# A change to a kernel

A Trainium2 kernel in Tile. Each change is traced through the code before it is run; then its result is given, and at the end why.

## The inputs

From the reference program:

~~~python
D_MODEL = 1024
BATCH = 1
SEQ = 1024
DEPTH = 1
M_HEADS = 4
M_HEAD_DIM = D_MODEL // M_HEADS
M_WIDTH = M_HEADS * M_HEAD_DIM
M_CONV = 4
M_CHUNK = 128
R_HEAD_DIM = 64
R_WIDTH = D_MODEL
R_HEADS = R_WIDTH // R_HEAD_DIM
R_DECAY_RANK = 64
R_AAA_RANK = 64
R_GATE_RANK = 128
R_GN_EPS = 64e-5
D_FF = 128 * ((8 * D_MODEL // 3 + 127) // 128)
LN_EPS = 1e-5
ALPHA = (2 * DEPTH) ** 0.25
BETA = (8 * DEPTH) ** -0.25
R_COLS = 3 * R_WIDTH + R_DECAY_RANK + R_AAA_RANK + R_GATE_RANK
W_IN_SPLITS = (M_WIDTH, M_WIDTH, M_WIDTH, M_WIDTH, M_HEADS, M_HEADS, R_COLS, D_MODEL, D_MODEL)
W_IN_COLS = 4 * M_WIDTH + 2 * M_HEADS + R_COLS + 2 * D_MODEL
R_SPLITS = (R_WIDTH, R_WIDTH, R_WIDTH, R_DECAY_RANK, R_AAA_RANK, R_GATE_RANK)
kernel_name = 'hybrid_mlstm_rwkv7_macaron_deepnorm'
_first_inputs = setup_inputs
_narrow_inputs = setup_inputs
~~~

The reference program's inputs, by name, type and shape:

~~~text
x: float32 [1, 1024, 1024]
ffn1_w_gate: float32 [1, 1024, 2816]
ffn1_w_up: float32 [1, 1024, 2816]
ffn1_w_down: float32 [1, 2816, 1024]
ln1_g: float32 [1, 1024]
ln1_b: float32 [1, 1024]
w_in: float32 [1, 1024, 9480]
m_conv_w: float32 [1, 4, 2048]
m_conv_b: float32 [1, 2048]
m_i_bias: float32 [1, 4]
m_f_bias: float32 [1, 4]
m_norm_g: float32 [1, 1024]
r_mu: float32 [1, 3328]
r_w0: float32 [1, 1024]
r_w2: float32 [1, 64, 1024]
r_a0: float32 [1, 1024]
r_a2: float32 [1, 64, 1024]
r_g2: float32 [1, 128, 1024]
r_k_k: float32 [1, 1024]
r_k_a: float32 [1, 1024]
r_r_k: float32 [1, 16, 64]
r_gn_g: float32 [1, 1024]
r_gn_b: float32 [1, 1024]
w_branch_a: float32 [1, 1024, 1024]
w_branch_b: float32 [1, 1024, 1024]
w_out: float32 [1, 1024, 1024]
ln2_g: float32 [1, 1024]
ln2_b: float32 [1, 1024]
ffn2_w_gate: float32 [1, 1024, 2816]
ffn2_w_up: float32 [1, 1024, 2816]
ffn2_w_down: float32 [1, 2816, 1024]
ln3_g: float32 [1, 1024]
ln3_b: float32 [1, 1024]
~~~

## The kernel

This version passes the check below. Parts that the changes do not touch are left out, as marked.

~~~python
import math
from contextlib import ExitStack, contextmanager
import concourse.bass as bass
import concourse.tile as tile
from concourse import mybir
from concourse.masks import make_identity
F32 = mybir.dt.float32
F32R = mybir.dt.float32r
I32 = mybir.dt.int32
AF = mybir.ActivationFunctionType
ALU = mybir.AluOpType
AX = mybir.AxisListType
PSUM = bass.MemoryType.PSUM
P = 128
T = 1024
D = 1024
NK = D // P
DFF = 2816
NF = DFF // P
ALPHA = 2.0 ** 0.25
LN_EPS = 1e-5
DECAY = math.exp(-0.5)
ALL = slice(None)
LOW = 100000
MAGIC = float(0x5F3759DF)
class Net:
    def __init__(self, ctx, tc, ins, out):
        self.ctx, self.tc, self.nc, self.I, self.out = ctx, tc, tc.nc, ins, out
        tp = lambda **kw: ctx.enter_context(tc.tile_pool(**kw))
        self.cp = tp(name="cp", bufs=1)
        self.gp = {}
        self.sp = self.rp = self.ep = self.wp = None
        self.pp = tp(name="pp", bufs=1, space=PSUM)
        self.dp = tp(name="dp", bufs=1, space=bass.MemoryType.DRAM)
        self.n = 0
    def nm(self, s):
# ... lines 37 to 43 stand in the diff
    def shared(self, name, tags):
        with self.pool(name) as p:
            self.gp.update((t, p) for t in tags)
# ... lines 47 to 53 stand in the diff
            yield
    def s(self, tag, shape, dt=F32, bufs=2):
        if tag in self.GLOBAL:
            return self.gp[tag].tile(shape, dt, tag=tag, bufs=self.GLOBAL[tag], name=self.nm(tag))
        return self.sp.tile(shape, dt, tag=tag, bufs=bufs, name=self.nm(tag))
    def unit(self, shape=(P, T), dt=F32, tag="u"):
        return self.s(tag, list(shape), dt, bufs=self.UB)
    def half(self, shape=(P, 512), tag="v"):
        return self.s(tag, list(shape), bufs={"v": self.VB, "h": 6, "pj": 4, "vv": 2, "bv": 3}[tag])
    def low(self):
        return self.tc.high_priority(offset=-LOW)
    def high(self, n):
        return self.tc.high_priority(offset=n)
    @contextmanager
    def phase(self, name, UB=1, VB=2, MT="v", side=None):
        self.UB, self.VB, self.MT = UB, VB, MT
        with self.pool(name, side) as self.sp:
            yield
    def ps(self, tag, shape=(P, 512)):
        return self.pp.tile(list(shape), F32, tag=tag, bufs={"a": 1, "g": 2, "b": 2, "c": 2, "d": 1}[tag],
                            name=self.nm("ps" + tag))
    def consts(self):
        nc = self.nc
        self.ident = self.cp.tile([P, P], F32, name="ident")
        make_identity(nc, self.ident)
    def consts2(self):
# ... lines 80 to 85 left out
        self.same = self.cp.tile([P, P], F32R, name="same")
# ... lines 87 to 90 left out
        for e in range(2):
            for sl in range(2):
                strict = sl == 1 - e
                for half in range(2):
                    r = self.smask[64 * half:64 * half + 64, e, 64 * sl:64 * sl + 64]
                    nc.gpsimd.affine_select(r, r, pattern=[[1, 64]], compare_op=ALU.is_gt if strict else ALU.is_ge,
                                            fill=0.0, base=0, channel_multiplier=-1)
    def split(self, src, hi, lo, hi_eng="act", lo_eng="pool"):
        nc = self.nc
        if hi_eng == "act":
            nc.scalar.copy(hi, src)
        else:
            nc.vector.tensor_copy(hi, src)
        eng = nc.gpsimd if lo_eng == "pool" else nc.vector
        eng.tensor_tensor(lo, src, hi.bitcast(F32), op=ALU.subtract)
    def load_w(self, w, c0, k0=0, nk=NK, cols=P, lo_eng="pool", alt=""):
        hl = [self.s("w" + alt, [P, nk, cols], F32R) for _ in range(2)]
        n = 512 // cols
        for k in range(0, nk, n):
            raw = self.s("raw" + alt, [P, n, cols])
            r0 = (k0 + k) * P
            self.nc.sync.dma_start(raw, w[r0:r0 + n * P, c0:c0 + cols].rearrange("(k p) c -> p k c", p=P))
            self.split(raw, *self.cut(hl, ALL, slice(k, k + n)), lo_eng=lo_eng)
        return hl
    def mm3(self, out, a, b, first, last, more=False):
        for i, (u, v) in enumerate(((0, 0), (0, 1), (1, 0))):
            self.nc.tensor.matmul(out, a[u], b[v], start=first and i == 0, stop=last and i == 2, skip_group_check=more)
    @staticmethod
    def cut(pair, *idx):
        return tuple(t[idx] for t in pair)
    def rsqrt(self, v, y, shape, neg=False):
        nc = self.nc
        t = self.s("rst", list(shape), bufs=4)
        nc.vector.tensor_scalar(y.bitcast(I32), v.bitcast(I32), -0.5, MAGIC, op0=ALU.mult, op1=ALU.add)
        for _ in range(3):
# ... lines 126 to 128 left out
    def to_T(self, nat, tt, xT, banks="ad"):
        nc = self.nc
        for q in range(NK // 4):
            pt = self.ps(banks[q])
            for j in range(4):
                k = 4 * q + j
                nc.tensor.transpose(pt[:, j * P:(j + 1) * P], nat[:, k * P:(k + 1) * P], self.ident)
            hi, lo = (t[:, 4 * q:4 * q + 4, tt % 4 * P:(tt % 4 + 1) * P] for t in xT[tt // 4])
            p3 = pt.rearrange("p (k t) -> p k t", t=P)
            nc.scalar.copy(hi, p3)
            nc.vector.tensor_tensor(lo, p3, hi.bitcast(F32), op=ALU.subtract)
    def new_xT(self):
        return [self.s("xT", [P, NK, 512], F32R) for _ in range(2)]
    def x_at(self, xT, k, t0, n):
        h, o = t0 // 512, t0 % 512
        return tuple(t[:, k, o:o + n] for t in xT[h])
    def bcast_row(self, v, tag):
        t = self.s(tag, [P, D], bufs=1)
        self.nc.sync.dma_start(t, v[0:1, :].to_broadcast([P, D]))
        return t
    def big(self, pool):
        return pool.tile([P, NK, 512], F32R, tag=self.nm("xq"), bufs=1, name=self.nm("xq"))
    @staticmethod
    def halves(hl):
        return [tuple(t[:, 4 * c:4 * c + 4] for t in hl) for c in range(2)]
    def put(self, cmb, p, t, bank):
        nc = self.nc
        pt = self.ps(bank)
        for k in range(4):
            nc.tensor.transpose(pt[:, k * P:(k + 1) * P], t[:, k * P:(k + 1) * P], self.ident)
        hi, lo = (c[:, :, p * P:(p + 1) * P] for c in cmb)
        p3 = pt.rearrange("p (k t) -> p k t", t=P)
        nc.scalar.copy(hi, p3)
        nc.vector.tensor_tensor(lo, p3, hi.bitcast(F32), op=ALU.subtract)
    def put_sums(self, cmb, p, a1, a2, s1):
        tt_ = self.nc.vector.tensor_tensor
        self.put(cmb[0], p, a1[0], "a")
        tt_(s1, a2[0], a2[1], op=ALU.add)
        tt_(a2[0], a1[0], a2[0], op=ALU.subtract)
        self.put(cmb[1], p, a1[1], "c")
        tt_(a1[0], s1, a1[0], op=ALU.subtract)
        self.put(cmb[2], p, a1[0], "d")
        self.put(cmb[3], p, a2[0], "c")
        tt_(a1[1], a1[1], a1[0], op=ALU.subtract)
        self.put(cmb[4], p, s1, "a")
        self.put(cmb[5], p, a2[1], "c")
        self.put(cmb[6], p, a1[1], "d")
    def prod(self, ps, w, x, first, cs):
        for k in range(4):
            self.mm3(ps[:, cs], self.cut(w, ALL, k), self.cut(x, ALL, k, cs), first and k == 0, k == 3, not first)
    def raws(self, pre, f, k0, names=("gate", "up")):
        out = []
        for n in names:
            raw = self.ring("rw")
            self.nc.sync.dma_start(raw.rearrange("p (k c) -> p k c", c=P),
                                   self.I[f"{pre}_w_{n}"][0][k0 * 512:(k0 + 1) * 512, f * P:(f + 1) * P]
                                   .rearrange("(k p) c -> p k c", p=P))
            out.append(raw)
        return out
    def cut_w(self, t):
        hl = self.ring("wr"), self.ring("wr")
        self.split(t, *hl)
        return [x.rearrange("p (k c) -> p k c", c=P) for x in hl]
    def weights(self, b11, b12, b21, b22):
        sub = lambda o, a, b: self.nc.vector.tensor_tensor(o, a, b, op=ALU.subtract)
        t1, t2, t3, t4 = (self.ring("tw") for _ in range(4))
        out = {}
        out[0] = self.cut_w(b11)
        sub(t1, b12, b11)
        sub(t2, b22, t1)
        out[2] = self.cut_w(t2)
        out[1] = self.cut_w(b21)
        sub(t3, b22, b12)
        out[3] = self.cut_w(t3)
        out[4] = self.cut_w(t1)
        sub(t4, b21, t2)
        out[5] = self.cut_w(t4)
        out[6] = self.cut_w(b22)
        return out
    def gate_up(self, cmb, f, ws, hD, c0=0, c1=512):
        nc = self.nc
        cs = slice(c0, c1)
        add = lambda o, a, b: nc.vector.tensor_tensor(o, a[:, cs], b, op=ALU.add)
        pr = lambda ps, i, first: self.prod(ps, ws[i], cmb[i], first, cs)
        p1, sg0, u2, u3, up1, sg1, up0 = (self.ring("e", c1 - c0) for _ in range(7))
        X, Y, Z = self.ps("g"), self.ps("b"), self.ps("c")
# ... lines 215 to 222 stand in the diff
        add(u2, Y, p1)
        pr(X, 1, False)
        nc.scalar.activation(sg0, X[:, cs], AF.Silu)
        pr(Y, 3, False)
        add(u3, Y, p1)
        pr(Z, 4, True)
        add(up1, Z, u3)
        pr(Y, 5, False)
        add(sg1, Y, p1)
        nc.scalar.activation(sg1, sg1, AF.Silu)
        nc.vector.scalar_tensor_tensor(up1, sg1, 0.5, up1, op0=ALU.mult, op1=ALU.mult)
        store(1, up1)
        pr(Z, 6, False)
        add(up0, Z, u2)
        nc.vector.scalar_tensor_tensor(up0, sg0, 0.5, up0, op0=ALU.mult, op1=ALU.mult)
# ... lines 238 to 252 stand in the diff
        self.gate_up(cmb, 0, ws, hD, 0, 256)
# ... lines 254 to 304 stand in the diff
                    nc.vector.scalar_tensor_tensor(yd, yd, ALPHA, acc[j][c], op0=ALU.mult, op1=ALU.add)
                if t0 == 6:
# ... lines 307 to 331 stand in the diff
            self.mv = self.s("lnmv", [P, 2, 2], bufs=2)
        st = self.s("lnst", [P, 2, 6], bufs=2)
        for i in range(2):
            nc.vector.bn_stats(st[:, i], y[tt][:, i * 512:(i + 1) * 512])
        nc.vector.bn_aggr(self.mv[:, tt % 2], st)
        nb = self.s("lnn", [P, 1], bufs=2)
        nc.vector.tensor_scalar(nb, self.mv[:, tt % 2, 0:1], -1.0, None, op0=ALU.mult)
        nc.scalar.activation(y[tt], y[tt], AF.Identity, bias=nb)
        nc.vector.tensor_tensor(y[tt], y[tt], gb, op=ALU.mult)
        if tt % 2 == 0:
            return
        v = self.s("lnv", [P, 2], bufs=2)
        r = self.s("lnr", [P, 2], bufs=2)
        nc.vector.tensor_scalar(v, self.mv[:, :, 1], 1.0, LN_EPS, op0=ALU.mult, op1=ALU.add)
        self.rsqrt(v, r, (P, 2))
        for i in range(2):
            t = y[tt - 1 + i]
            nc.vector.scalar_tensor_tensor(t, t, r[:, i:i + 1], bb, op0=ALU.mult, op1=ALU.add)
            then(tt - 1 + i)
    def vectors(self):
        nc, I = self.nc, self.I
        spec = [("r_mu", 26), ("r_a0", 8), ("r_w0", 8), ("r_k_k", 8), ("r_k_a", 8), ("r_r_k", 8), ("r_gn_g", 8), ("r_gn_b", 8),
                ("m_conv_b", 16), ("m_norm_g", 8), ("m_conv_w", 64)]
        self.V = {}
        cols = []
        cur, used, start = None, 0, 0
        for name, n in spec:
            if cur is None or used + n > P:
                cur = [len(cols), 0, []]
                cols.append(cur)
                used = 0
            cur[2].append((name, n, used))
            used += n
            cur[1] = used
        for gi, used, items in cols:
            nat = self.s("vnat", [P, P], bufs=1)
            for name, n, o in items:
                src = I[name][0]
                if name == "m_conv_w":
                    src = src.rearrange("j (k p) -> (j k) p", p=P)
                elif name == "r_r_k":
                    src = src.rearrange("(k a) p -> k (a p)", a=2)
                else:
                    src = src.rearrange("(k p) -> k p", p=P)
                nc.sync.dma_start(nat[o:o + n, :], src)
# ... lines 377 to 389 left out
    def proj_many(self, xT, items, w=None, alts=None, halves=(0, 1), ps=None, lo_eng="pool"):
        w = self.I["w_in"][0] if w is None else w
        alts = alts or [""] * len(items)
        ws = [self.load_w(w, c0, lo_eng=lo_eng, alt=alt) for (c0, _), alt in zip(items, alts)]
        for hh in halves:
            for wt, alt, (_, evict) in zip(ws, alts, items):
                p = self.ps(ps or ("g" if alt else "a"))
                for k in range(NK):
                    self.mm3(p, self.cut(wt, ALL, k), self.x_at(xT, k, hh * 512, 512), k == 0, k == NK - 1)
                evict(hh, p)
    def shifted(self, c0, mi, tag="v"):
# ... lines 401 to 404 left out
        def evict(hh, p):
            s = self.half(tag=tag)
# ... lines 407 to 412 left out
            outs.append(s)
        return (c0, evict), outs
    R0 = 4104
    def rwkv_small(self, x1T):
# ... lines 417 to 427 left out
        self.gdD, self.wadD = self.dram("gdD", P), self.dram("wadD", 2 * P)
        i0, wa = self.shifted(self.R0 + 3072, 24)
        i1, gd = self.shifted(self.R0 + 3200, 25)
        self.proj_many(x1T, [i0, i1], alts=["", "f"])
        for hh in range(2):
            sl = slice(hh * 512, hh * 512 + 512)
            nc.scalar.activation(wa[hh][0:64], wa[hh][0:64], AF.Tanh)
            hi, lo = (self.s("v", [P, 512], F32R, bufs=self.VB) for _ in range(2))
            self.split(wa[hh], hi, lo, lo_eng="dve")
            for i, (t, r) in enumerate(((hi, 0), (lo, 0), (lo, 64), (hi, 64))):
                nc.sync.dma_start(self.wadD[64 * i:64 * i + 64, sl], t[r:r + 64].bitcast(F32))
            nc.scalar.activation(gd[hh], gd[hh], AF.Sigmoid)
            nc.sync.dma_start(self.gdD[:, sl], gd[hh])
    def rwkv_prep(self, x1T, p):
        nc, I, V = self.nc, self.I, self.V
        csl = slice(p * P, (p + 1) * P)
        raw = self.half([P, 4, P])
        for i, w in enumerate((I["r_w2"], I["r_a2"])):
            for j in range(2):
                nc.sync.dma_start(raw[64 * j:64 * j + 64, i], w[0][:, csl])
        wah = self.s("wah", [P, 2, P], F32R, bufs=1)
        wal = self.wal
        nc.vector.tensor_copy(wah, raw[:, 0:2])
        for i in range(2):
            r = slice(64 * i, 64 * i + 64)
            nc.vector.tensor_tensor(wal[r, i], raw[r, i], wah[r, i].bitcast(F32), op=ALU.subtract)
        o = dict(p=p, wah=wah, wal=wal)
        def proj(j):
            it, outs = self.shifted(self.R0 + 1024 * j + p * P, 8 * j + p, "vv" if j == 2 else "pj")
            self.proj_many(x1T, [it])
# ... lines 458 to 461 left out
    def rwkv_half(self, o, hh):
        nc, V, v = self.nc, self.V, self.half
# ... lines 464 to 472 left out
        sl = slice(hh * 512, hh * 512 + 512)
        AR = self.s("AR", [P, 4, 256], bufs=3)
# ... lines 475 to 493 left out
        wad = [self.s("v", [P, 512], F32R, bufs=self.VB) for _ in range(2)]
        for i in range(2):
            nc.gpsimd.dma_start(wad[i], self.wadD[i * P:(i + 1) * P, sl])
# ... lines 497 to 505 left out
        for c in (slice(j * P, j * P + P) for j in range(4)):
# ... lines 507 to 510 left out
        A = other(AR)
        nc.vector.tensor_tensor(A[:, :, :, 1:], c4(nkn)[:, :, :, 1:], c4(Pd)[:, :, :, :63], op=ALU.mult)
        nc.gpsimd.tensor_scalar(A[:, :, :, 0:1], c4(nkn)[:, :, :, 0:1], 1.0, None, op0=ALU.mult)
# ... lines 514 to 523 left out
        hi, lo = (self.s("v", [P, 512], F32R, bufs=self.VB) for _ in range(2))
        self.split(t1, hi, lo, lo_eng="dve")
        pq = self.ps("b")
        nc.tensor.matmul(pq, self.same, hi, start=True, stop=False)
        nc.tensor.matmul(pq, self.same, lo, start=False, stop=True)
        bv = self.half(tag="bv")
        nc.vector.tensor_tensor(bv, pq, o["V"][hh], op=ALU.mult)
        return dict(u=2 * p + hh, p=p, hh=hh, AR=AR, BK=BK, PC=PC, bv=bv, vv=o["V"][hh])
    def rwkv_scores(self, o):
        nc = self.nc
        AR, BK = o["AR"], o["BK"]
        SC = o["SC"] = self.s("SC", [P, 2, 4, 2, P], bufs=2)
        for i in range(2):
            pts = [self.ps("b"), self.ps("b")]
            for j in range(4):
                n2, e = 2 * i + j // 2, j % 2
                for h in range(2):
                    hs = slice(64 * h, 64 * h + 64)
                    nc.tensor.matmul(pts[h][:, j * P:(j + 1) * P], BK[hs, n2, e * P:(e + 1) * P],
                                     AR[hs, n2, e * P:(e + 1) * P], start=True, stop=True)
# ... lines 544 to 548 left out
        LD, XD = (self.dp.tile([32, 32, 32], F32, tag=t_, bufs=3, name=self.nm(t_)) for t_ in ("LD", "XD"))
        for q in range(4):
            e = 1 - q // 2
            src = SC[32 * q:32 * q + 32, e, :, :, 32 * q:32 * q + 32]
            nc.sync.dma_start(LD[8 * q:8 * q + 8].rearrange("m s t -> s m t"), src.rearrange("s n h t -> s (n h) t"))
# ... lines 554 to 557 left out
        for g in range(4):
            gs = slice(32 * g, 32 * g + 32)
# ... lines 560 to 563 left out
        for s in range(31):
            J, n = s // 4 + 1, 31 - s
            row = L0[:, s:s + 1, s + 1:] if s < 16 else L1[:, s - 16:s - 15, s - 15:]
            if J <= 2:
                for j in range(J):
                    xs = X[:, j, s + 1:]
                    nc.vector.scalar_tensor_tensor(xs, row[:, 0], X[:, j, s:s + 1], xs, op0=ALU.mult, op1=ALU.add)
                continue
            tv = tmp[:, :J * n].rearrange("p (c t) -> p c t", t=n)
            nc.vector.tensor_tensor(tv, row.to_broadcast([P, J, n]),
# ... lines 574 to 585 left out
    def rwkv_inverse(self, o):
        nc = self.nc
        SC, XD = o["SC"], o["XD"]
# ... lines 589 to 602 left out
        for e in range(2):
            hs = slice(64 * (1 - e), 64 * (1 - e) + 64)
            nc.vector.transpose(XN[hs], x4(e)[hs, :, 0:32])
        YB = XN
        pt = self.ps("b", (P, 8, 64))
        for e in range(2):
            q0 = 2 * (1 - e)
            r0, r1 = slice(32 * q0, 32 * q0 + 32), slice(32 * q0 + 32, 32 * q0 + 64)
# ... lines 611 to 615 left out
        for e in range(2):
            q0 = 2 * (1 - e)
            r0, r1 = slice(32 * q0, 32 * q0 + 32), slice(32 * q0 + 32, 32 * q0 + 64)
# ... lines 619 to 621 left out
    def rwkv_chain(self, o):
        nc = self.nc
        AR, SC, BN, UV, XT, PC = (o[k] for k in ("AR", "SC", "BN", "UV", "XT", "PC"))
        H = [slice(0, 64), slice(64, 128)]
# ... lines 626 to 654 left out
    def rwkv_out(self, o):
        nc = self.nc
        SC, UV, AR = (o[k] for k in ("SC", "UV", "AR"))
        Y = o["Y"] = AR[:, :, 0:P].rearrange("p n (h v) -> p n h v", v=64)
        H = [slice(0, 64), slice(64, 128)]
        py = self.ps("b", (P, 4, 2, 64))
# ... lines 661 to 667 left out
    def rwkv_post(self, o):
        nc, V = self.nc, self.V
        p, hh, Y = (o[k] for k in ("p", "hh", "Y"))
        g2 = self.s("g2", [P, P], bufs=1)
        nc.sync.dma_start(g2, self.I["r_g2"][0][:, p * P:(p + 1) * P])
        sl = slice(hh * 512, hh * 512 + 512)
# ... lines 674 to 697 left out
        gd = self.half()
        nc.sync.dma_start(gd, self.gdD[:, sl])
        nc.tensor.matmul(pg, g2, gd, start=True, stop=True)
        nc.vector.scalar_tensor_tensor(z, z, V["r_gn_b"][:, p:p + 1], pg, op0=ALU.add, op1=ALU.mult)
        nc.scalar.dma_start(self.yrD[p * P:(p + 1) * P, sl], z)
    def dram(self, name, rows, cols=T):
        return self.dp.tile([rows, cols], F32, tag=name, name=name)
    def conv_proj(self, x1T, i):
# ... lines 706 to 718 left out
        self.proj_many(x1T, [(i * P, evict)], alts=["f"])
    def raw_proj(self, x1T, c0, dst):
# ... lines 721 to 725 left out
        self.proj_many(x1T, [(c0, evict)], alts=["f"])
    def v_proj(self, x1T, h):
        nc = self.nc
        ws = [self.load_w(self.I["w_in"][0], 2048 + 256 * h, k0=4 * j, nk=4, cols=256, alt="f") for j in range(2)]
        for q in range(2):
            ps = [self.ps("g", (P, 2, 256)) for _ in range(2)]
            for j in range(2):
                for i in range(4):
                    for k in range(4):
                        self.mm3(ps[i // 2][:, i % 2], self.x_at(x1T, 4 * j + k, (4 * q + i) * P, P), self.cut(ws[j], ALL, k),
# ... lines 736 to 741 left out
    def fillers(self, x1T):
        self.qkD, self.vD, self.moD = self.dram("qkD", 2048), self.dram("vD", 1024), self.dram("moD", 1024)
        self.gD = self.dram("gD", 2048)
# ... lines 745 to 750 left out
        return [kinds[k].pop(0) for k in 8 * "cm" + 4 * "cv" + 4 * "c" + 16 * "g"]
# ... lines 752 to 754 left out
    def mlstm_gates(self, x1T):
        nc, I = self.nc, self.I
        tmp = self.half([P, 16, 8, 4])
        free = list(range(16))
        sm = lambda keep=None: self.cp.tile([P, 8, 4], F32, name=keep) if keep else tmp[:, free.pop()]
        raw = self.s("raw", [P, NK, 36])
        nc.gpsimd.memset(raw, 0.0)
        src = I["w_in"][0]
        for j in range(2):
            nc.sync.dma_start(raw[:, :, 32 * j:32 * j + 4],
                              src[:, 4096 + 4 * j:4100 + 4 * j].rearrange("(k p) c -> p k c", p=P))
        w = self.s("w", [P, NK, 100], F32R)
        self.split(raw, w[:, :, 0:36], w[:, :, 64:100])
        nc.scalar.copy(w[:, :, 36:64], raw[:, :, 4:32])
        bias = self.cp.tile([100, 1], F32, name="mbias")
        nc.gpsimd.memset(bias, 0.0)
        nc.sync.dma_start(bias[0:4], I["m_i_bias"].rearrange("o h -> h o"))
        nc.sync.dma_start(bias[32:36], I["m_f_bias"].rearrange("o h -> h o"))
        ii, lf = sm(), sm()
        cst = self.half([P, 4, P])
# ... lines 775 to 780 left out
        for hh in range(2):
            p = self.ps("a")
            for k in range(NK):
# ... lines 784 to 786 left out
                nc.tensor.matmul(p[0:100], w[:, k], xh, start=k == 0, stop=k == NK - 1)
                if k == 0:
                    nc.tensor.matmul(p[0:36], w[:, k, 0:36], xl, start=False, stop=False)
            g = self.half([100, 512])
# ... lines 791 to 798 left out
        e, w1, ln, t = (sm() for _ in range(4))
# ... lines 800 to 820 left out
        def rows(a, c):
            nb = self.half([P, 4, P])
            nc.vector.tensor_copy(nb, b1(a, c))
            pr = self.ps("b", (P, 4, P))
            for h in range(4):
                nc.tensor.transpose(pr[:, h], nb[:, h], self.ident)
            return pr
        self.rows = rows
        cmb = cm.rearrange("p (o s) -> p o s", o=1).to_broadcast([P, 4, P])
        for c in range(8):
            pr = rows(u, c)
            dm = self.half([P, 4, P])
            tt_(dm, pr, cmb, op=ALU.add)
# ... lines 834 to 855 left out
    def mlstm_init(self):
        self.C = [self.s(f"C{h}", [P, 2, 257], bufs=1) for h in range(4)]
        self.hmD = self.dram("hmD", 1024)
        self.cmT = self.s("cmT", [P, P], bufs=1)
        self.causal(self.cmT, -1, [[1, P]])
    def mlstm_chunk(self, c):
        nc, V = self.nc, self.V
        u, mu, sin, flo, wk, dC = (self.mg[k] for k in ("u", "mu", "sin", "flo", "wk", "dC"))
        tsl = slice(c * P, (c + 1) * P)
        sc1 = lambda t, h: t[:, c, h:h + 1]
        qT, kT, mo = (self.s(n, [P, NK, P], bufs=2) for n in ("qT", "kT", "mo"))
        for t_, src in ((qT, self.qkD[0:1024, tsl]), (kT, self.qkD[1024:2048, tsl]), (mo, self.moD[:, tsl])):
            nc.sync.dma_start(t_, src.rearrange("(k p) t -> p k t", p=P))
# ... lines 869 to 874 left out
        nc.gpsimd.tensor_tensor(mo, mo, V["m_norm_g"].rearrange("p (k o) -> p k o", o=1).to_broadcast([P, NK, P]),
                                op=ALU.mult)
        pr = self.rows(mu, c)
        E = self.half([P, 4, P])
# ... lines 879 to 897 left out
        for h in range(4):
# ... lines 899 to 909 left out
            if c < 7:
                for j in range(2):
                    pc = self.ps("ad"[j])[:, :257]
# ... lines 913 to 943 left out
    def load_T(self, src, xT, rows=None, cols=None):
        n = cols if rows is None else rows
        raw = self.s("rT", [P, T], bufs=3)
        if rows is not None:
            self.nc.sync.dma_start(raw, src[rows * P:(rows + 1) * P, :])
            for hh in range(2):
                self.split(raw[:, hh * 512:hh * 512 + 512], *(t[:, rows] for t in xT[hh]), lo_eng="dve")
        else:
            raw = raw.rearrange("p (k t) -> p k t", t=P)
            self.nc.sync.dma_start(raw, src[:, cols * P:(cols + 1) * P].rearrange("(k p) t -> p k t", p=P))
            c = slice(cols % 4 * P, (cols % 4 + 1) * P)
            self.split(raw, *(t[:, :, c] for t in xT[cols // 4]), lo_eng="dve")
    def gated(self, i, g0, evict):
        nc = self.nc
        def ev(hh, p):
            sl = slice(hh * 512, hh * 512 + 512)
            g = self.half(tag=self.MT)
            nc.sync.dma_start(g, self.gD[g0 + i * P:g0 + (i + 1) * P, sl])
            nc.scalar.activation(g, g, AF.Sigmoid)
            nc.vector.tensor_tensor(g, p, g, op=ALU.mult)
            evict(sl, g)
        return i * P, ev
    def branch_b(self, xT, js):
        its = [self.gated(i, 1024, lambda sl, g, i=i: self.nc.sync.dma_start(self.mbD[i * P:(i + 1) * P, sl], g)) for i in js]
        self.proj_many(xT, its, self.I["w_branch_b"][0], alts=["", "f"], ps="g", lo_eng="dve")
    def branch_a(self, i, evict):
        nc = self.nc
        def ev(sl, g):
            m = self.half(tag=self.MT)
            nc.sync.dma_start(m, self.mbD[i * P:(i + 1) * P, sl])
# ... lines 974 to 1021 stand in the diff
            gbb.extend((net.bcast_row(ins["ln1_g"], "lng"), net.bcast_row(ins["ln1_b"], "lnb")))
            net.consts2()
        def fin1(tt, y):
            if tt % 4 == 0:
                x1T.append(net.new_xT())
            net.layer_norm(tt, y, *gbb, lambda t: done1(t, y))
        def done1(tt, y):
            nc.sync.dma_start(x1D[row(tt), :], y[tt])
            net.to_T(y[tt], tt, x1T)
        ctx.enter_context(net.pool("pad", "right")).tile([P, 8], F32, tag="pad", bufs=1, name="pad")
        x, h1, h2 = ins["x"][0], net.dram("h1", DFF), net.dram("h2", DFF)
        gx, gw, xs = ExitStack(), ExitStack(), ExitStack()
        with net.rings("R1"):
            with net.pool("W1") as net.wp, net.pool("X1") as xp, net.pool("E1", "right") as net.ep:
# ... lines 1036 to 1086 stand in the diff
                    f()
        pr = net.rwkv_prep(x1T, 0)
        units = [net.rwkv_half(pr, 0)]
        net.mlstm_gates(x1T)
        units.append(net.rwkv_half(pr, 1))
        net.rwkv_scores(units[0])
        net.rwkv_inverse(units[0])
        net.rwkv_scores(units[1])
        for u in range(16):
            if u % 2 == 0 and u < 14:
                pr = net.rwkv_prep(x1T, u // 2 + 1)
            with net.high(3000):
                net.rwkv_chain(units[u])
                with tc.issue_after(units[u]["last"].ins):
                    net.rwkv_out(units[u])
            if u % 2 and u < 14:
                units.append(net.rwkv_half(pr, 1))
            if u < 15:
                with net.high(2000):
                    net.rwkv_inverse(units[u + 1])
            if u % 2 == 0 and u < 14:
                units.append(net.rwkv_half(pr, 0))
            if u < 14:
                with net.high(3000):
                    net.rwkv_scores(units[u + 2])
            net.rwkv_post(units[u])
    with net.phase("C", UB=1, VB=5, MT="h"):
        net.mlstm_init()
        yrT = [net.new_xT() for _ in range(2)]
        for k in range(NK):
# ... lines 1117 to 1137 stand in the diff
        'ln3_g', 'ln3_b']
_OUTS = [((1, T, D), 'float32')]
def kernel(**inputs):
    import numpy as _np
    import concourse.bacc as _bacc
    import concourse.tile as _tile
    from concourse import mybir as _mybir
    from concourse.bass_utils import run_bass_kernel_spmd as _run
    nc = _bacc.Bacc("TRN2", target_bir_lowering=False, num_devices=1)
    arrays, args = {}, {}
    for name in _INS:
        a = _np.ascontiguousarray(inputs[name])
        arrays[f"in_{name}_dram"] = a
        args[name] = nc.dram_tensor(f"in_{name}_dram", a.shape, _mybir.dt.from_np(a.dtype), kind="ExternalInput").ap()
    outs = []
    for i, (shape, dtype) in enumerate(_OUTS):
        dt = _mybir.dt.from_np(_np.dtype(dtype))
        outs.append(nc.dram_tensor(f"out_{i}_dram", shape, dt, kind="ExternalOutput").ap())
    with _tile.TileContext(nc) as tc:
        build(tc, args, outs[0])
    r = _run(nc, [arrays], core_ids=[0])
    return r.results[0]["out_0_dram"]
~~~

## The check

Each version is built for the chip and then run in the instruction-level simulator with its race detector on. The run must end, and the outputs must be finite and agree with the reference within bounds. A version can fail by a data race, a semaphore race, a deadlock, NaN or inf, wrong values, a read of memory that it has not written, or a refusal by the build. The simulator fills memory that was never written with NaN and refuses most reads of bytes that still belong to an earlier tile. Tile gives a tile its slot at its first write; tiles of one tag take their slots in the order in which the code first writes them, while other ready work may be reordered; a deadlock over slots is found when the kernel is built. The race detector takes semaphore waits and drains, with what follows from them, as order. Queue order serves between TensorE's matmuls and transposes, except in the row-tile case below; on another engine it does not order a compute instruction's write after an earlier compute instruction's read, whatever the distance. It also counts as data races, when nothing orders them, two engines on one PSUM bank and 32-partition quadrant, reads included; two matmuls from different row tiles of one tiling mode into one bank and quadrant; and two Pool instructions in which different Q7 cores both read or both write the same 16 partitions, the cores being counted from each operand's start partition. A wait on an engine's compute instruction covers its earlier compute instructions. Most reads of SBUF or PSUM bytes last written under another tensor's name are refused, padding included.

## Change 1, to the kernel above

~~~diff
--- before.py
+++ after.py
@@ -37,7 +37,7 @@
         self.n += 1
         return f"{s}_{self.n}"
     GLOBAL = {"xT": 4, "raw": 2, "w": 4, "rawf": 2, "wf": 4, "f": 2, "bnd3": 2}
-    RING = {"rw": (8, F32), "tw": (6, F32), "wr": (14, F32R), "e": (14, F32)}
+    RING = {"rw": (8, F32), "tw": (6, F32), "wr": (14, F32R), "e": (14, F32), "hr": (4, F32)}
     def pool(self, name, side=None):
         return self.tc.tile_pool(name=name, bufs=1, side=side, reuse_waits="tile")
     @contextmanager
@@ -47,7 +47,8 @@
             yield
     def ring(self, tag, n=512):
         bufs, dt = self.RING[tag]
-        return {"e": self.ep, "wr": self.wp}.get(tag, self.rp).tile([P, 512], dt, tag=tag, bufs=bufs, name=self.nm(tag))[:, :n]
+        w = 384 if tag == "hr" else 512
+        return {"e": self.ep, "wr": self.wp}.get(tag, self.rp).tile([P, w], dt, tag=tag, bufs=bufs, name=self.nm(tag))[:, :n]
     @contextmanager
     def rings(self, name):
         with self.pool(name, "right") as self.rp:
@@ -215,8 +216,7 @@
         hv = hD[f * P:(f + 1) * P, :].rearrange("r (p e t) -> r e p t", e=2, t=P)
         dma = (nc.scalar if f == NF - 1 else nc.sync).dma_start
         def store(e, t):
-            for p in range(c0 // P, c1 // P):
-                dma(hv[:, e, p], t[:, p * P - c0:(p + 1) * P - c0])
+            dma(hv[:, e, c0 // P:c1 // P], t.rearrange("r (p t) -> r p t", t=P))
         pr(X, 0, True)
         nc.scalar.copy(p1, X[:, cs])
         pr(Y, 2, True)
@@ -238,15 +238,15 @@
         store(0, up0)
     def gate_first(self, pre, src, cmb, hD):
         nc = self.nc
-        B = []
-        def pair(p):
-            a = [[self.ring("e") for _ in range(2)] for _ in range(2)]
+        B, A = [], []
+        for p in range(4):
+            A.append([[self.ring("e") for _ in range(2)] for _ in range(2)])
             for e in range(2):
                 for c in range(2):
-                    nc.sync.dma_start(a[e][c], src[(2 * p + e) * P:(2 * p + e + 1) * P, c * 512:(c + 1) * 512])
+                    nc.sync.dma_start(A[p][e][c], src[(2 * p + e) * P:(2 * p + e + 1) * P, c * 512:(c + 1) * 512])
             if p < 2:
                 B.extend(self.raws(pre, 0, p))
-            self.put_sums(cmb, p, *a, self.ring("tw"))
+        pair = lambda p: self.put_sums(cmb, p, *A[p], self.ring("tw"))
         pair(0)
         pair(1)
         ws = self.weights(*B)
@@ -254,51 +254,55 @@
         pair(2)
         pair(3)
         self.gate_up(cmb, 0, ws, hD, 256, 512)
-        self.gate_rest(pre, cmb, hD, 1)
+        return self.gate_rest(pre, cmb, hD, 1)
     def gate_rest(self, pre, cmb, hD, f0):
+        wd = self.I[f"{pre}_w_down"][0]
         for f in range(f0, NF):
             ws = self.weights(*(self.raws(pre, f, 0) + self.raws(pre, f, 1)))
+            if f == NF - 1:
+                ahead = [self.row_load(wd, hD, 0, 3, i) for i in range(2)]
             if f == 0:
                 self.gate_up(cmb, f, ws, hD, 0, 256)
                 self.gate_up(cmb, f, ws, hD, 256, 512)
             else:
                 self.gate_up(cmb, f, ws, hD)
-    def down_all(self, pre, src, hD, ln_cb, hook=None):
-        nc = self.nc
-        wd = self.I[f"{pre}_w_down"][0]
-        y, late = [], []
+        return ahead
+    def row_load(self, wd, hD, t0, n, f):
+        hr, raws = self.ring("hr", n * P), [self.ring("rw") for _ in range(2)]
+        self.nc.sync.dma_start(hr, hD[f * P:(f + 1) * P, t0 * P:(t0 + n) * P])
+        for c in range(2):
+            self.loaded = self.nc.sync.dma_start(raws[c], wd[f * P:(f + 1) * P, c * 512:(c + 1) * 512])
+        return hr, raws
+    def down_all(self, wd, nf, src, hD, ln_cb, hook=None, ahead=()):
+        nc = self.nc
+        y, late, ahead = [], [], list(ahead)
         if self.wp is self.sp:
             self.ring("wr")
-        for tag, shape, bufs in (("lng", [P, D], 1), ("hr", [P, 384], 4), ("lnb", [P, D], 1)):
-            self.s(tag, shape, bufs=bufs)
         for t0, n in ((0, 3), (3, 3), (6, 2)):
             acc = [[self.ps(tag) for _ in range(2)] for tag in "gbc"[:n]]
-            for f in range(NF):
-                hr = self.s("hr", [P, 384], bufs=4)[:, :n * P]
-                nc.sync.dma_start(hr, hD[f * P:(f + 1) * P, t0 * P:(t0 + n) * P])
+            for f in range(nf):
+                hr, raws = ahead.pop(0) if ahead else self.row_load(wd, hD, t0, n, f)
+                if (t0, f) == (6, 17):
+                    self.held = self.loaded
                 h = self.ring("wr", n * P), self.ring("wr", n * P)
                 self.split(hr, *h, lo_eng="dve")
                 ds = []
                 for c in range(2):
-                    raw = self.ring("rw")
-                    dma = nc.sync.dma_start(raw, wd[f * P:(f + 1) * P, c * 512:(c + 1) * 512])
-                    if (t0, f) == (6, 17):
-                        self.loaded = dma
                     d = self.ring("wr"), self.ring("wr")
-                    self.split(raw, *d, lo_eng="dve")
+                    self.split(raws[c], *d, lo_eng="dve")
                     ds.append(d)
-                if f == 4 and t0 == 0 and hook:
+                if f == min(4, nf // 4) and t0 == 0 and hook:
                     hook()
-                if f % 3 == 2 and late:
+                if (f % 3 == 2 if nf == NF else f % 2) and late:
                     late.pop(0)()
-                if f == 12:
+                if f == nf // 2:
                     for tt in range(t0, t0 + n):
                         t = self.unit()
                         nc.sync.dma_start(t, src[tt * P:(tt + 1) * P, :])
                         y.append(t)
                 for j in range(n):
                     for c in range(2):
-                        self.mm3(acc[j][c], self.cut(h, ALL, slice(j * P, (j + 1) * P)), ds[c], f == 0, f == NF - 1)
+                        self.mm3(acc[j][c], self.cut(h, ALL, slice(j * P, (j + 1) * P)), ds[c], f == 0, f == nf - 1)
             for j in range(n):
                 for c in range(2):
                     yd = y[t0 + j][:, c * 512:(c + 1) * 512]
@@ -307,25 +311,6 @@
                     ln_cb(t0 + j, y)
                 else:
                     late.append(lambda tt=t0 + j: ln_cb(tt, y))
-    def load_row(self, w, f, lo_eng="pool"):
-        raw = self.unit()
-        self.nc.sync.dma_start(raw, w[f * P:(f + 1) * P, :])
-        hl = self.unit(dt=F32R), self.unit(dt=F32R)
-        self.split(raw, *hl, lo_eng=lo_eng)
-        return hl
-    def down(self, hs, ds, y, first, tts, cb, t0=0):
-        nc = self.nc
-        for tt in tts:
-            for dhf in range(2):
-                dsl = slice(dhf * 512, dhf * 512 + 512)
-                po = self.ps("c")
-                for j in range(len(hs)):
-                    self.mm3(po, self.cut(hs[j], ALL, slice((tt - t0) * P, (tt - t0 + 1) * P)), self.cut(ds[j], ALL, dsl),
-                             j == 0, j == len(hs) - 1)
-                yd = y[tt][:, dsl]
-                nc.vector.scalar_tensor_tensor(yd, yd, ALPHA if first else 1.0, po, op0=ALU.mult, op1=ALU.add)
-            if cb:
-                cb(tt)
     def layer_norm(self, tt, y, gb, bb, then):
         nc = self.nc
         if tt % 2 == 0:
@@ -974,48 +959,17 @@
             nc.vector.tensor_tensor(g, g, m, op=ALU.add)
             evict(sl, g)
         return self.gated(i, 0, ev)
-    def mix_first(self, xT, i):
-        it = self.branch_a(i, lambda sl, g: self.nc.sync.dma_start(self.mgD[i * P:(i + 1) * P, :], g))
-        self.proj_many(xT, [it], self.I["w_branch_a"][0], alts=["f" if i % 2 else ""], halves=(0,), ps="g", lo_eng="dve")
-    def mix_out(self, hT, y, ln_cb, load_y):
-        nc = self.nc
-        def hl():
-            t = self.unit(dt=F32R)
-            return t[:, 0:512], t[:, 512:1024]
-        def merge(hh, js, ps):
-            hs = [hl() for _ in js]
-            self.proj_many(hT, [self.branch_a(j, lambda sl, g, h=h: self.split(g, *h, lo_eng="dve"))
-                                for j, h in zip(js, hs)], self.I["w_branch_a"][0], ["", "f"], halves=(hh,), ps=ps, lo_eng="dve")
-            return hs
-        def rows(g):
-            return [self.load_row(self.I["w_out"][0], j, "dve") for j in (2 * g, 2 * g + 1)]
-        def merged(g):
-            hs = [hl() for _ in range(2)]
-            for j, h in zip((2 * g, 2 * g + 1), hs):
-                m = self.half(tag=self.MT)
-                nc.sync.dma_start(m, self.mgD[j * P:(j + 1) * P, :])
-                self.split(m, *h, lo_eng="dve")
-            return hs
-        first = rows(0), merged(0)
-        load_y(0)
-        early = {(0, 3): merge(0, (6, 7), "g"), (1, 0): merge(1, (0, 1), "b")}
-        for hh in range(2):
-            for g in range(NK // 2):
-                if hh == g == 0:
-                    ds, hs = first
-                else:
-                    ds = rows(g)
-                    hs = early.get((hh, g)) or (merge(1, (2 * g, 2 * g + 1), "g") if hh else merged(g))
-                if (hh, g) == (0, 3):
-                    load_y(1)
-                self.down(hs, ds, y, g == 0, range(4 * hh, 4 * hh + 4), ln_cb if g == NK // 2 - 1 else None, 4 * hh)
+    def mix(self, xT, js, halves=(0,)):
+        its = [self.branch_a(j, lambda sl, g, j=j: self.nc.sync.dma_start(self.mgD[j * P:(j + 1) * P, sl], g)) for j in js]
+        alts = ["", "f"] if len(js) == 2 else ["f" if js[0] % 2 else ""]
+        self.proj_many(xT, its, self.I["w_branch_a"][0], alts, halves=halves, ps="g", lo_eng="dve")
 def build(tc, ins, out):
     with ExitStack() as ctx:
         net = Net(ctx, tc, ins, out)
         nc = tc.nc
         net.consts()
         x1D, x2D = (net.dp.tile([T, D], F32, tag=n, name=n) for n in ("x1D", "x2D"))
-        net.yrD, net.mbD, net.mgD = net.dram("yrD", 1024), net.dram("mbD", 1024), net.dram("mgD", 768, 512)
+        net.yrD, net.mbD, net.mgD = net.dram("yrD", 1024), net.dram("mbD", 1024), net.dram("mgD", 1024)
         row = lambda tt: slice(tt * P, (tt + 1) * P)
         x1T, gbb = [], []
         def hook1():
@@ -1036,51 +990,47 @@
                 d = net.big(xp)
                 s4 = d[:, 0:4], d[:, 4:8]
                 (a22, s1), (s3, a12), (s2, a11) = (net.halves([net.big(xp) for _ in range(2)]) for _ in range(3))
-                net.gate_first("ffn1", x, [a11, a12, s2, s3, s1, a22, s4], h1)
+                ahead = net.gate_first("ffn1", x, [a11, a12, s2, s3, s1, a22, s4], h1)
             gx.enter_context(net.shared("gx", ("xT",)))
             gw.enter_context(net.shared("gw", [t for t in net.GLOBAL if t != "xT"]))
             with net.phase("A", UB=6, side="right"):
                 net.wp = net.sp
-                net.down_all("ffn1", x, h1, fin1, hook1)
+                net.down_all(ins["ffn1_w_down"][0], NF, x, h1, fin1, hook1, ahead)
         middle(net, ins, x1T, x1D)
-        y, gb2 = [], []
-        def load_ln():
-            gb2.extend((net.bcast_row(ins["ln2_g"], "lng"), net.bcast_row(ins["ln2_b"], "lnb")))
-        def load_y(hh):
-            for tt in range(4 * hh, 4 * hh + 4):
-                nc.sync.dma_start(y[tt], x1D[row(tt), :])
-        def fin2(tt):
-            net.layer_norm(tt, y, *gb2, lambda t: nc.sync.dma_start(x2D[row(t), :], y[t]))
+        gw.close()
+        gb2, gb3 = [], []
         c2 = slice(0, 512), slice(512, 1024)
-        with net.phase("D", UB=10, VB=5, side="right"):
-            load_ln()
-            v = [net.half() for _ in range(5)]
-            yt = [net.s("y", [P, D], bufs=8) for _ in range(8)]
-            y.extend(yt[4:] + yt[:4])
-            net.mix_out(net.hmT, y, fin2, load_y)
-            a, b = net.new_xT(), net.new_xT()
-            gw.close()
+        def rows(v):
+            return net.bcast_row(ins[v + "_g"], "lng"), net.bcast_row(ins[v + "_b"], "lnb")
+        def fin2(tt, y):
+            net.layer_norm(tt, y, *gb2, lambda t: done2(t, y))
+        def done2(tt, y):
+            nc.sync.dma_start(x2D[row(tt), :], y[tt])
+            if tt % 2:
+                net.put_sums(cmb, tt // 2, *([t[:, c] for c in c2] for t in y[tt - 1:tt + 1]), net.ring("tw"))
+        with net.rings("R2"):
             xp = xs.enter_context(net.pool("X2"))
-            (a11, a12), (s2, s3), (s1, a22) = net.halves(a), net.halves(b), net.halves([net.big(xp) for _ in range(2)])
+            (a11, a12), (s2, s3) = (net.halves(net.new_xT()) for _ in range(2))
+            s1, a22 = net.halves([net.big(xp) for _ in range(2)])
             d = net.big(xp)
             cmb = [a11, a12, s2, s3, s1, a22, (d[:, 0:4], d[:, 4:8])]
-            for p in range(4):
-                net.put_sums(cmb, p, *([y[2 * p + e][:, c] for c in c2] for e in range(2)), net.half())
-        with net.rings("R2"):
-            net.wp = net.rp
-            with net.pool("E2", "right") as net.ep:
-                net.gate_rest("ffn2", cmb, h2, 0)
+            with net.phase("O", UB=5, side="right"):
+                net.wp = net.sp
+                net.down_all(ins["w_out"][0], NK, x1D, net.mgD, fin2, lambda: gb2.extend(rows("ln2")))
+            with net.pool("E2", "right") as net.ep, net.pool("W2", "right") as net.wp:
+                ahead = net.gate_rest("ffn2", cmb, h2, 0)
             xs.close()
             with net.phase("F", UB=6, side="right"):
-                gb3 = []
-                net.down_all("ffn2", x2D, h2,
+                gb3.extend(rows("ln3"))
+                net.wp = net.sp
+                net.down_all(ins["ffn2_w_down"][0], NF, x2D, h2,
                              lambda tt, y: net.layer_norm(tt, y, *gb3, lambda t: nc.sync.dma_start(out[0, row(t), :], y[t])),
-                             lambda: gb3.extend((net.bcast_row(ins["ln3_g"], "lng"), net.bcast_row(ins["ln3_b"], "lnb"))))
+                             None, ahead)
         gx.close()
 def middle(net, ins, x1T, x1D):
     nc, tc = net.nc, net.tc
     with net.phase("B", VB=4):
-        with tc.issue_after(net.loaded.ins):
+        with tc.issue_after(net.held.ins):
             net.rwkv_small(x1T)
             with net.low():
                 for f in net.fillers(x1T):
@@ -1117,21 +1067,25 @@
             net.load_T(net.yrD, yrT, rows=k)
         for c in range(4):
             net.mlstm_chunk(c)
-        hmT = net.hmT = [net.new_xT()]
+        hmT = [net.new_xT()]
         with net.low():
             for i in range(0, NK, 2):
                 net.branch_b(yrT, (i, i + 1))
             for c in range(4):
                 net.load_T(net.hmD, hmT, cols=c)
             for i in range(4):
-                net.mix_first(hmT, i)
+                net.mix(hmT, (i,))
         for c in range(4, 8):
             net.mlstm_chunk(c)
         for i in range(4, 6):
-            net.mix_first(hmT, i)
+            net.mix(hmT, (i,))
         hmT.append(net.new_xT())
         for c in range(4, 8):
             net.load_T(net.hmD, hmT, cols=c)
+    with net.phase("D", VB=6):
+        net.mix(hmT, (6, 7))
+        for j in range(0, NK, 2):
+            net.mix(hmT, (j, j + 1), (1,))
 _INS = ['x', 'ffn1_w_gate', 'ffn1_w_up', 'ffn1_w_down', 'ln1_g', 'ln1_b', 'w_in', 'm_conv_w', 'm_conv_b', 'm_i_bias',
         'm_f_bias', 'm_norm_g', 'r_mu', 'r_w0', 'r_w2', 'r_a0', 'r_a2', 'r_g2', 'r_k_k', 'r_k_a', 'r_r_k', 'r_gn_g',
         'r_gn_b', 'w_branch_a', 'w_branch_b', 'w_out', 'ln2_g', 'ln2_b', 'ffn2_w_gate', 'ffn2_w_up', 'ffn2_w_down',
~~~

### Trace

1. The diff in order.
- RING and `ring` gain "hr", 4 slots of [P, 384] in `self.rp`.
- `store` becomes one DMA over a 3-D view of hD.
- `gate_first` loads all four pairs ("e", 16 tiles over 14 slots) before any `put_sums`.
- `gate_rest` prefetches two rows ("hr", "rw") and returns them; `row_load` is new.
- `down_all` takes wd, nf and ahead. The hook trip, late trips, y-load trip and `held` follow nf.
- `load_row`, `down`, `mix_first` and `mix_out` go; `mix` writes mgD, now [1024, 1024].
- `build` closes gw earlier and runs w_out through `down_all` in phase "O" (UB=5). `done2` calls `put_sums` (PSUM "a", "c", "d"; "tw") inside it.
- E2 gets a W2 pool for "wr"; phase F sets wp = sp. `middle` uses `net.held` and gains phase "D".

2. `store`: `hv` is [r, e, p, t], so `hv[:, e, c0 // P:c1 // P]` is [128, 4, 128] for 0..512 and [128, 2, 128] for 256..512. `t` is `ring("e", c1 - c0)`, rearranged to the same shape. The innermost run is 128 contiguous floats on both sides, and the partition is dim 0 of the SBUF side. The shapes agree.

3. Do 16 "e" loads over 14 slots block themselves in `gate_first`? Loads 15 and 16 wait for two of pair 0's tiles. `put_sums` for pair 0 needs A[0], loaded first, one "tw" and banks a, c, d. B is issued at p = 0 and 1, ahead of loads 15 and 16. Nothing pair 0 needs stands behind the waiting DMAs.
After pairs 0 and 1, A[2] and A[3] hold 8 slots and 6 remain for the seven tiles of the first `gate_up`. First writes run p1, u2, sg0, u3, up1, sg1, up0. Before `add(up0, Z, u2)`, p1 has its last read in `add(sg1, Y, p1)` and u3 in `add(up1, Z, u3)`. With slots taken from a free pool, the seventh tile finds one.

4. `ahead`: at f = 21 the four gate/up raws and four row raws total 8 "rw" slots, after the previous trip's four were consumed by `weights`. The rows read h1[0:128, 0:384] and h1[128:256, 0:384], stored at f = 0 and 1 under the same DRAM tile. The tiles live in `rp`, which outlasts E1 and W1. `down_all` pops them at t0 = 0, f = 0 and 1. No fault there.

5. `held`: at (6, 17) in ffn1, `ahead` is empty, so `row_load` has just set `self.loaded` to its c = 1 DMA. That is the instruction the earlier code kept, and `middle` runs after ffn1's `down_all`. The name is bound in time.

6. `mix`: halves (0,) for j = 0..5 in phase C, (6, 7) and then half 1 for all j in D. That covers every 128-row block and both 512-column halves of mgD before `row_load` reads it. `gated` uses `self.MT`; phase D's default "v" is accepted by `half`. Coverage is complete.

7. Run phase O with nf = 8 and n = 3, 3, 2. The hook fires at f = min(4, 2) = 2 with t0 = 0, so gb2 is filled before any `fin2`. The y loads come at f = 4. Late calls pop at f = 1, 3, 5, 7.
- Group t0 = 0: y[0], y[1], y[2] take three of the five "u" slots. The group ends with late = [0, 1, 2].
- Group t0 = 3: at f = 0 the matmuls first write acc in "g", "b" and "c", two tiles each. `ps` gives "c" only 2 bufs, so both "c" banks are held until `acc[2][0]` and `acc[2][1]` are read at the end of the group.
- f = 1: `fin2(0)` returns from `layer_norm` early, since tt is even.
- f = 3: `fin2(1)` finishes rows 0 and 1, then `done2(1)` calls `put_sums` for pair 0.

8. Can that `put_sums` get its banks? It does `self.put(cmb[0], p, a1[0], "a")`, which is free, then `self.put(cmb[1], p, a1[1], "c")`. The "c" tile is first written after group t0 = 3's acc tiles in code order, and tiles of one tag keep that order, so it cannot slip in between the groups. It waits for `acc[2]` to be released.

9. What releases `acc[2]`? `scalar_tensor_tensor(yd, yd, ALPHA, acc[j][c], ...)` with j = 2 uses y[5]. Its load is issued at f = 4: `t = self.unit()`, with 5 bufs under UB=5.
At that point y[0] and y[1] are still needed by the blocked puts: y[0] by `a1[1]` and later `tt_(a1[0], s1, a1[0])`, y[1] by `put(cmb[5], p, a2[1], "c")`. y[2] is needed by `fin2(2)` and by row 3's completion in the next group. y[3] and y[4] take the last two slots, so y[5] needs the slot of y[0] or y[1].

10. Does the loop close? y[5] waits for y[0] or y[1]. Those wait for the "c" puts, the puts wait for `acc[2]`, and `acc[2]` waits for y[5].
Could y[2] go sooner? It is paired with y[3] in `layer_norm`; `fin2(3)` only enters `late` after group t0 = 3, so no. Could "c" be free? Three row blocks times two banks use "gbc" whole, so no. No reordering of other ready work breaks a cycle of slots.

11. ffn1 and F differ. UB is 6 there, so y[0] to y[5] all have slots. ffn1's `done1` uses `to_T` on banks a and d, and F's callback only stores.

12. Space in O, per partition: xT 65,536, X2 49,152, rw 16,384, tw 12,288, hr 6,144, wr 28,672, u 20,480, lng and lnb 8,192. The sum is 206,848 of about 212,992 bytes. The const pool and small layer-norm tiles must fit in the remaining 6,144; lines that size them are left out, so the total cannot be formed.

13. Weighing: the slot cycle in phase O holds on every schedule and is expected to be found at build. A space refusal is only possible. The forecast is a deadlock over the "u" slots and the "c" banks.

Verdict before the run: it deadlocks (chance of passing: 4 in 100).

### Result

The version deadlocked.

~~~text
DeadlockException: Deadlock detected!
Tile u_4075_22229 (needed by I-22230, InstDMACopy from kernel.py::301) is waiting for a slot of tag 'u' of pool 'O' (bufs=5); all of that tag's slots are held by u_3976_21830, u_3977_21832, u_3978_21834, u_4073_22225, u_4074_22227.
Tile psc_4058_22145 (needed by I-22146, InstMatmult from kernel.py::159) is waiting for a slot of tag 'c' of pool 'pp' (bufs=2); all of that tag's slots are held by psc_4010_21972, psc_4011_21973.
Tile rw_4303_23295 (needed by I-23296, InstDMACopy from kernel.py::184) is waiting for a slot of tag 'rw' of pool 'R2' (bufs=8); all of that tag's slots are held by rw_4229_22889, rw_4230_22891, rw_4231_22893, rw_4232_22895, rw_4271_23145, rw_4272_23147, rw_4273_23149, rw_4274_23151.
If the tiles on a line above must be live at the same time, raise bufs= for their tag or give some of them another tag.
  line 1110, in kernel: with _tile.TileContext(nc) as tc:
~~~

## Trying a fix

Steps 7 to 10 found this fault. In pool 'O' (bufs=5) `u_4075_22229` is y[5], waiting while y[0] to y[4] hold 'u'; `psc_4058_22145` is the blocked put, with 'c' held by `psc_4010_21972` and `psc_4011_21973`, the tiles of acc[2]. The 'rw' line of 'R2' is likely a consequence. The repair takes `put_sums` off the accumulators' banks.

~~~diff
--- before.py
+++ after.py
@@ -167,12 +167,12 @@
         tt_(s1, a2[0], a2[1], op=ALU.add)
         tt_(a2[0], a1[0], a2[0], op=ALU.subtract)
-        self.put(cmb[1], p, a1[1], "c")
+        self.put(cmb[1], p, a1[1], "d")
         tt_(a1[0], s1, a1[0], op=ALU.subtract)
-        self.put(cmb[2], p, a1[0], "d")
-        self.put(cmb[3], p, a2[0], "c")
+        self.put(cmb[2], p, a1[0], "a")
+        self.put(cmb[3], p, a2[0], "d")
         tt_(a1[1], a1[1], a1[0], op=ALU.subtract)
         self.put(cmb[4], p, s1, "a")
-        self.put(cmb[5], p, a2[1], "c")
-        self.put(cmb[6], p, a1[1], "d")
+        self.put(cmb[5], p, a2[1], "d")
+        self.put(cmb[6], p, a1[1], "a")
     def prod(self, ps, w, x, first, cs):
         for k in range(4):
~~~

Banks a and d are outside "gbc", so pair 0 finishes after `fin2(1)` and frees y[0] and y[1] before y[5] needs a slot. In the last group y[6] takes the second freed slot, and y[7] one from pair 1, finished by `fin2(3)` at f = 1. No bytes are added, whereas UB=6 would leave 2,048 of step 12's 6,144. The risks are space in O, where left-out constants count, and a later fault that the deadlock hid. Chance of passing: 84 in 100.

The patched version passed the check.

The pass confirms that moving the puts of `put_sums` from bank "c" to "a" and "d" cures the fault and that phase "O" fits; it was not run on a chip. Every line of change 1 stays; the bank choices in `put_sums` date from before it. Seven puts now share two single-buffered banks, where "a", "c" and "d" gave them four, and this holds in `gate_first` too, where the tries showed no need for it. That the "rw" line was a consequence agrees with the pass.

## Why change 1 failed

A callback inside a row group may wait only for tiles that can be released without the slots it still holds. The rule comes from the code's `bufs` counts and the message. Before the change, the `put_sums` calls for ffn2 ran only after `mix_out` had issued all its work, with all eight rows in "y" slots of their own (bufs=8), and in `down` each "c" tile was released by the one add into `y` that read it.

On a chip. The build stops while the instructions are being ordered, so no program exists and nothing reaches a chip.

The trace in hindsight. Steps 7 to 10 decided it, and the runs bear them out.

Step 1 has one slip: `held` does not follow nf, since its test `(t0, f) == (6, 17)` is fixed; the forecast does not rest on it. The recounted figures agree, among them 206,848 bytes, 8 "rw" tiles at the last trip, and 6 free "e" slots.

Step 12's space doubt, which rested on left-out lines, is settled by the patched version, which changes no pool size. Step 3's 16 loads over 14 "e" slots stand unchanged in the patched version, and it builds and passes, as that step expected. The trace did not mention the wait for an "rw" slot, a third line of the message.

To carry over. When a callback that takes PSUM tiles is moved into a loop whose accumulators hold every buffer of a tag, check whether releasing those accumulators needs an SBUF slot that the callback itself still holds.
